# A change to a kernel

A Trainium2 kernel in raw Bass. Each change is traced through the code before it is run; then its result is given, and at the end why.

## The inputs

From the reference program:

~~~python
D_MODEL = 1024
BATCH = 1
SEQ = 512
DEPTH = 2
BLOCK = 128
A_WIDTH = D_MODEL // 2
A_HEAD_DIM = 64
A_HEADS = A_WIDTH // A_HEAD_DIM
A_KV_HEADS = A_HEADS // 4
WINDOW = 128
B_WIDTH = D_MODEL - A_WIDTH
SSM_GROUP = 16
SSM_GROUPS = B_WIDTH // SSM_GROUP
SSM_STATE = 64
DT_MIN = 0.001
DT_MAX = 0.1
C_WIDTH = D_MODEL
C_HEADS = A_HEADS
C_HEAD_DIM = C_WIDTH // C_HEADS
C_KV_HEADS = C_HEADS // 4
IDX_HEADS = 8
IDX_DIM = 64
TOPK_MAX = 256
NUM_BUCKETS = 32
REL_MAX_DIST = 1024
EPS = 1e-6
NEG_INF = -1e30
EVEN_SPLITS = (A_WIDTH, A_KV_HEADS * A_HEAD_DIM, A_KV_HEADS * A_HEAD_DIM, A_WIDTH, B_WIDTH, B_WIDTH)
ODD_SPLITS = (C_WIDTH, C_KV_HEADS * C_HEAD_DIM, C_KV_HEADS * C_HEAD_DIM, C_WIDTH,
              IDX_HEADS * IDX_DIM, IDX_DIM, IDX_HEADS)
N_EVEN = (DEPTH + 1) // 2
N_ODD = DEPTH // 2
HEAD_DIM = 64
N_HEADS_TOTAL = D_MODEL // HEAD_DIM
N_MEM_HEADS = 4
N_MIX_HEADS = N_HEADS_TOTAL - N_MEM_HEADS
D_MIX = N_MIX_HEADS * HEAD_DIM
MEM_TOKENS = 256
D_FF = 2816
def setup_inputs(seed=0):
    out = dict(first_inputs(seed))
    for name, value in second_inputs(seed + 1).items():
        if name != "x":
            out[name + "_2"] = value
    return out
def setup_inputs(seed=0):
    import zlib
    import numpy as np
    out = dict(_drawn_inputs(seed))
    spreads = {}
    factors = {'norm_g': 3.103,
     'ev_q_norm_g': 8.0,
     'ev_k_norm_g': 8.0,
     'ev_sinks': 4.864,
     'ev_ssm_log_dt': 3.827,
     'ev_ssm_a_re': 200.0,
     'ev_ssm_a_im': 3.757,
     'ev_ssm_b_re': 4.757,
     'ev_ssm_b_im': 4.728,
     'ev_ssm_c_re': 4.676,
     'ev_ssm_c_im': 4.864,
     'ev_glu_b': 8.0,
     'od_q_norm_g': 8.0,
     'od_k_norm_g': 8.0,
     'norm_mem_2': 4.65,
     'conv_b_2': 18.815,
     'norm_ffn_2': 3.645,
     'b_forget_2': 54.024}
    for name, (base, spread) in spreads.items():
        noise = np.random.default_rng([zlib.crc32(name.encode()), seed]).standard_normal(out[name].shape)
        drawn = base * np.exp(spread * noise) if base else spread * noise
        out[name] = __import__('jax').numpy.asarray(drawn.astype(out[name].dtype))
    for name, factor in factors.items():
        out[name] = (out[name] * factor).astype(out[name].dtype)
    return out
~~~

## The kernel

This version passes the check below. Parts that the changes do not touch are left out, as marked.

~~~python
import math
from contextlib import ExitStack
import numpy as np
import concourse.bass as bass
from concourse import mybir
F32 = mybir.dt.float32
F32R = mybir.dt.float32r
BF16 = mybir.dt.bfloat16
I32 = mybir.dt.int32
ALU = mybir.AluOpType
ACT = mybir.ActivationFunctionType
P = 128
S = 512
T = S // P
D = 1024
KD = D // P
# ... lines 17 to 20 left out
AH, AD, AKV = 8, 64, 2
CH, CD, CKV = 8, 128, 2
# ... lines 23 to 26 left out
FH, FD = 12, 64
# ... lines 28 to 42 left out
    def at(self, n):
        return self.base + n
# ... lines 45 to 49 left out
    def at(self, n):
        return self.base + n
class Weights:
# ... lines 53 to 78 left out
    def fetch(self, slot, buffer, kk, nn, pieces):
        self.arrived[buffer] += 16 * len(pieces) * (kk * nn // PIECE if buffer == THIRD else 1)
        self.raws.append((slot, buffer, kk, nn, pieces, self.free[buffer]))
        return self.arrived[buffer]
    def take_slot(self, kk, nn, r, need, lo_by_pool, hi_by_act):
        n = len(self.slots)
        self.slots.append((kk, nn, r, need))
        self.lo_by_pool.append(int(lo_by_pool))
        self.hi_by_pool.append(int(not hi_by_act))
# ... lines 88 to 261 left out
def block_kernel(nc, t, out):
    ctx = ExitStack()
    with ctx:
# ... lines 265 to 269 left out
        def wide(w, c0, width, kd=KD):
            first = len(W.slots)
            for c in range(c0, c0 + width, 256):
                n = min(256, c0 + width - c)
                W.add(kd, n, [(0, tiles(w, 0, kd)[:, :, c:c + n])])
            return first
# ... lines 276 to 283 left out
        AW, CW, FW = AH * AD, CH * CD, FH * FD
        u0 = AW + 256 + 512
        w_ev_u = [wide(ev, u0, 128), wide(ev, u0 + 128, 128), wide(ev, u0 + 256, 256)]
        w_ev_q = wide(ev, 0, AW)
        w_ev_k = len(W.slots)
        W.add(KD, 2 * AD, [(0, tiles(ev, 0, KD)[:, :, AW:AW + 2 * AD])])
        w_ev_ga = [wide(ev, AW + 256, 256), 0]
        w_ev_v = wide(ev, AW + 128, 128)
        w_ev_ga[1] = wide(ev, AW + 512, 256)
        w_ev_gb = [wide(ev, AW + 256 + 1024, 256), wide(ev, AW + 256 + 1280, 128), 0]
# ... lines 294 to 296 left out
        w_ev_gb[2] = wide(ev, AW + 256 + 1408, 128)
        w = deep(t["ev_w_out"][0], 0, KD)
        w_ev_out = [[w, w + 1], [w + 2, w + 3]]
        w_od_qi = [wide(od, 2 * CW + 512, 256), 0]
        w_od_ki = len(W.slots)
        ki0 = 2 * CW + 512 + IH * ID
        W.add(KD, ID + IH, [(0, tiles(od, 0, KD)[:, :, ki0:ki0 + ID + IH])])
        w_od_qi[1] = wide(od, 2 * CW + 512 + 256, 256)
        w_od_k = wide(od, CW, 256)
        w_od_q = wide(od, 0, CW)
        w_od_v = wide(od, CW + 256, 256)
        w_od_gate = wide(od, CW + 512, CW)
        def deep_half(w, half, k_first, k_tiles):
            first = len(W.slots)
            for k in range(k_first, k_first + k_tiles, 4):
                kk = min(4, k_first + k_tiles - k)
                W.add(kk, 512, [(0, tiles(w, k, kk)[:, :, half * 512:half * 512 + 512])])
            return first
        w_od_out = [deep_half(t["od_w_out"][0], 0, 0, KD), 0]
        w_mem_k, w_mem_v, w_q, w_k, w_v, w_qm, w_out = ([0, 0] for _ in range(7))
        PARTS = ((0, 6), (6, 8), (14, 8))
        w_up, w_down = {}, {}
        for layer in range(2):
            w_mem_k[layer] = wide(t["w_mem_kv_2"][layer], 0, 256)
            w_mem_v[layer] = wide(t["w_mem_kv_2"][layer], 256, 256)
        w_od_out[1] = deep_half(t["od_w_out"][0], 1, 0, KD)
        for layer in range(2):
            w_in = (fox, dil)[layer]
            w_q[layer], w_k[layer], w_v[layer] = [0] * 3, [0] * 3, [0] * 3
            w_q[layer][0] = wide(w_in, 0, 256)
# ... lines 327 to 334 stand in the diff
                w_v[layer][i] = wide(w_in, 2 * FW + 256 * i, 256)
            w_out[layer] = deep(t["w_out_2"][layer], 0, KD)
            for part, (u0, units) in enumerate(PARTS):
                w_up[layer, part] = len(W.slots)
                down = tiles(t["w_down_2"][layer], u0, units)
                quarters = {f"{odd + 1}{half + 1}": down[:, odd::2, half * 512:half * 512 + 512] for odd in range(2) for half in range(2)}
                up = tiles(t["w_up_2"][layer], 0, KD)
                for i in range(u0, u0 + units):
                    if i == u0 + units - 2:
                        arrived_12 = W.add_first_quarter(units // 2, quarters["12"])
                    W.add(KD, 256, [(0, up[:, :, i * P:(i + 1) * P]), (P, up[:, :, DFF + i * P:DFF + (i + 1) * P])], i >= SPLIT, part > 0 and i == u0)
                w_down[layer, part] = W.add_group(units // 2, quarters, arrived_12)
        h = sb("h", [P, T, D])
        h_at = nc.sbuf_base - T * D * 4
        x_hi = sb("x_hi", [P, KD, S], F32R)
        x_lo = sb("x_lo", [P, KD, S], F32R)
        col = sb("col", [P, C_COLS])
        ident = sb("ident", [P, P])
        head_sum = sb("head_sum", [P, 3])
        head_sel32, head_sel = sb("head_sel32", [LO + FH, FH]), sb("head_sel", [LO + FH, FH], F32R)
        eps_col = sb("eps_col", [P, 1])
        pih_col = sb("pih_col", [P, 1])
        neg_sink = sb("neg_sink", [P, AH])
        glu_half = sb("glu_half", [P, 16])
        seam_stat = sb("seam_stat", [P, 3, T])
        ps = ctx.enter_context(nc.psum_tensor("ps", [P, 8, 512], F32))
        bias_rows = nc.dram_tensor("bias_rows", [2, AH, BX], F32, kind="Internal")
        decay_rows = nc.dram_tensor("decay_rows", [FH, 7, P], F32, kind="Internal")
        dve_link, act_link = sig("dve_link"), sig("act_link")
# ... lines 364 to 424 left out
        class Seam:
            def __init__(self, out_, gain, banks, normed):
                self.out, self.gain, self.banks, self.normed = out_, gain, banks, normed
                self.rooted, self.inverted, self.scaled = tally("norm_rooted", T), tally("norm_inverted", T), tally("norm_scaled", T)
                self.turned, self.hi_ready, self.x_ready = tally("norm_turned", 8), tally("norm_hi", 8), tally("norm_x", 2 * KD)
# ... lines 430 to 433 left out
            def turn(self, pe, tile):
                pe.wait_ge(self.scaled.s, self.scaled.at(tile + 1))
                for k in range(KD):
                    mm = pe.transpose(self.bank(k)[:, (tile % 2) * P:(tile % 2) * P + P], self.normed[:, tile % 2, k * P:(k + 1) * P],
                                      ident[:, :])
                    if tile % 2 == 1 and k % 2 == 1:
                        mm.then_inc(self.turned.s, 1)
# ... lines 441 to 474 left out
            def scalar(self, act):
                link = linker(act, act_link)
                normed = self.normed
                def scaled(tile):
                    act.wait_ge(self.out.added.s, self.out.added.at(4 + tile + 1))
                    if tile >= 2:
                        act.wait_ge(self.turned.s, self.turned.at(4 if tile == 3 else 1))
# ... lines 482 to 487 left out
                def hi(half):
                    for k in range(4, KD):
                        act.wait_ge(self.turned.s, self.turned.at(4 * half + k // 2 + 1))
# ... lines 491 to 497 left out
            def vector(self, dve):
# ... lines 499 to 508 left out
                def high_low(k, half):
                    dve.wait_ge(self.turned.s, self.turned.at(4 * half + k // 2 + 1))
# ... lines 511 to 560 left out
        class Entry(Seam):
            def __init__(self, gain, banks, normed, arrived):
                self.gain, self.banks, self.normed = gain, banks, normed
                self.rooted, self.inverted, self.scaled = tally("norm_rooted", T), tally("norm_inverted", T), tally("norm_scaled", T - 1)
                self.turned, self.hi_ready, self.x_ready = tally("norm_turned", 8), tally("norm_hi", 2 * KD), tally("norm_x", 2 * KD)
                self.arrived, self.second_squared, self.second_scaled = arrived, sem("entry_squared"), sem("entry_scaled")
            def turn_two(self, pe, first):
# ... lines 568 to 570 left out
                for k in range(KD):
# ... lines 572 to 574 left out
                    if k % 2 == 1:
                        mm.then_inc(self.turned.s, 1)
# ... lines 577 to 601 left out
            def scalar(self, act, cols_in):
                link = linker(act, act_link)
                def squared(tile):
                    act.wait_ge(self.arrived[tile], 16)
                    if tile >= 2:
                        act.wait_ge(self.turned.s, self.turned.at(4))
# ... lines 608 to 615 left out
                def hi(half):
                    for k in range(KD):
                        act.wait_ge(self.turned.s, self.turned.at(4 * half + k // 2 + 1))
# ... lines 619 to 661 left out
        class EvenLayer:
# ... lines 663 to 665 left out
            def __init__(self):
# ... lines 667 to 678 left out
                self.inv, self.rows = place("a_inverse", 72, [P, T, LO + FH]), place("a_rows", 86, [LO + FH, S], F32R)
                self.pick = place("a_pick", 30, [LO + FH, FH, AD], F32R)
# ... lines 681 to 718 left out
                self.root_ready, self.inv_turned, self.inv_high, self.inv_split = (
                    tally("head_" + n, 1) for n in ("rooted", "turned", "high", "split"))
                self.inv_ready, self.spread = tally("head_inverted", 2), tally("head_spread", 6)
                self.scaled, self.turned, self.copied, self.summed, self.freed, self.glu_summed = (
                    sem("a_" + n) for n in ("scaled", "turned", "copied", "summed", "freed", "glu_summed"))
# ... lines 724 to 730 left out
                for i, (slot, j) in enumerate(((w_ev_u[0], 0), (w_ev_u[1], 0), (w_ev_u[2], 0), (w_ev_u[2], 1))):
                    b.append((slot, j, 4 + i))
# ... lines 733 to 746 left out
                for i, s in enumerate((-1, 1, 2, 3, 4, 5, 14, 14)):
                    self.gate_fill.setdefault(s, []).append((self.gate_first + i // 2, 4 * (i % 2)))
# ... lines 749 to 795 left out
            def tensor(self, pe):
# ... lines 797 to 875 left out
                def turn_inverse():
                    pe.wait_ge(self.inv_ready.s, self.inv_ready.at(2))
                    for tile in range(T):
                        mm = pe.transpose(ps[0:LO + FH, 6, tile * P:(tile + 1) * P], self.inv[:, tile, :], ident[:, :])
# ... lines 880 to 944 left out
            def attend(self, pe):
# ... lines 946 to 957 left out
                def turn(s):
# ... lines 959 to 969 left out
                    mm.then_inc(self.turned, 1)
# ... lines 971 to 1047 left out
            def scalar(self, act):
                link = linker(act, act_link)
                def evacuate(m, dst, func=ACT.Copy):
                    slot, j, bank = self.units[m]
                    if m < 4:
                        act.wait_ge(W.used, slot + 1)
                    elif self.ends(m):
                        act.wait_ge(W.used, slot + 1)
                    else:
                        act.wait_ge(self.block_done, self.told(m))
                    act.activation(dst, ps[:, bank, :], func).then_inc(self.evacuated, 1)
# ... lines 1059 to 1093 left out
                def evacuate_t(j):
                    evacuate(self.unit("t", j), self.bt[:, j // 2, j % 2, :])
                def evacuate_q(i):
                    evacuate(self.q_unit(i), self.q[:, i, :])
# ... lines 1098 to 1128 left out
                act.activation(self.pick[:, :, :], head_sel32[:, :].unsqueeze(2).to_broadcast([LO + FH, FH, AD]), ACT.Copy)
                evacuate(17, self.ga[0][:, :])
# ... lines 1131 to 1136 left out
                act.activation(self.rows[:, :], ps[0:LO + FH, 6, :], ACT.Copy).then_inc(self.inv_high.s, 1)
                spread_c(4)
                evacuate(18, self.ga[1][:, :])
                evacuate(19, self.tm[:, :, :, :].rearrange("p k d n -> p (k d n)"))
# ... lines 1141 to 1143 left out
                evacuate(20, self.vt)
                evacuate(21, self.ga[2][:, :])
# ... lines 1146 to 1148 left out
                evacuate(22, self.ga[3][:, :])
                act.wait_ge(self.y_made, 1)
                evacuate(23, self.v[:, :, :].rearrange("p t d -> p (t d)"))
# ... lines 1152 to 1159 left out
            def soft(self, act):
# ... lines 1161 to 1170 left out
                def copy(s):
# ... lines 1172 to 1176 left out
                    act.wait_ge(self.turned, s + 1)
# ... lines 1178 to 1233 left out
            def vector(self, dve):
# ... lines 1235 to 1394 left out
                dve.tensor_tensor(self.rows[LO:LO + FH, :], ps[LO:LO + FH, 6, :], self.rows[LO:LO + FH, :].bitcast(F32),
# ... lines 1396 to 1405 left out
            def weigh(self, dve):
                link = linker(dve, dve_link)
                def logits(s):
# ... lines 1409 to 1413 left out
                    for e in range(2):
                        hd, u = 2 * pair + e, (2 * s + e) % 4
                        if s >= 2:
                            dve.wait_ge(self.turned, s - 1)
# ... lines 1418 to 1505 left out
        def at(name, kb, shape, dt=F32):
            return at_a(name, 10 + kb, shape, dt)
        class OddLayer:
# ... lines 1509 to 1518 left out
            def __init__(self, seam, out_):
# ... lines 1520 to 1527 left out
                self.inv, self.rows = place("od_inverse", 48.25, [P, T, LO + FH]), place("od_rows", 70, [LO + FH, S], F32R)
# ... lines 1529 to 1538 left out
                self.root_ready, self.inv_turned, self.inv_high, self.inv_split = (
                    tally("head_" + n, 1) for n in ("rooted", "turned", "high", "split"))
                self.inv_ready, self.spread = tally("head_inverted", 2), tally("head_spread", 10)
                self.scored, self.logged, self.expd, self.scaled = (sem("o_" + n) for n in ("scored", "logged", "expd", "scaled"))
                self.turned, self.copied, self.summed, self.freed, self.made = (
                    sem("o_" + n) for n in ("turned", "copied", "summed", "freed", "made"))
# ... lines 1545 to 1548 left out
                for i, (slot, j) in enumerate(rest):
                    b.append((slot, j, i % 3))
                for i in range(3, 8):
                    b.append((w_od_gate + i // 2, i % 2, 3 if i % 2 else 7))
# ... lines 1553 to 1556 left out
                self.fill = {}
                n = 0
                for u in range(self.OUT[0]):
                    eighths = min(self.FILL[u % T], 4 * KD - n)
                    self.fill[u] = [(self.gate_unit + 4 + i // KD, i % KD) for i in range(n, n + eighths)]
                    n += eighths
                self.ready_at = {m: u for u, pieces in self.fill.items() for m, k in pieces if k == KD - 1}
# ... lines 1564 to 1583 left out
            def tensor(self, pe):
# ... lines 1585 to 1626 left out
                def turn_inverse():
                    pe.wait_ge(self.inv_ready.s, self.inv_ready.at(2))
                    for tile in range(T):
                        mm = pe.transpose(ps[0:LO + FH, 3, tile * P:(tile + 1) * P], self.inv[:, tile, :], ident[:, :])
                    mm.then_inc(self.inv_turned.s, 1)
                def spread(i):
# ... lines 1633 to 1637 left out
                    pe.matmul(ps[:, 4 + i % 4, :], head_sel[:, i:i + 1].to_broadcast([LO + FH, P]), self.rows[:, :],
# ... lines 1639 to 1671 left out
            def attend(self, pe):
# ... lines 1673 to 1685 left out
                def turn(u):
# ... lines 1687 to 1692 left out
                    mm.then_inc(self.turned, 1)
# ... lines 1694 to 1707 left out
                for u in range(n):
# ... lines 1709 to 1711 left out
                    for m, k in self.fill.get(u, ()):
# ... lines 1713 to 1735 left out
            def scalar(self, act):
# ... lines 1737 to 1743 left out
                def evacuate(m, dst, func=ACT.Copy):
                    act.activation(dst, done(m), func).then_inc(self.evacuated, 1)
# ... lines 1746 to 1761 left out
                for m in range(2):
                    evacuate(m, self.qi[:, m, :])
# ... lines 1764 to 1770 left out
                for n in range(24):
                    m = self.ki_unit + 1 + n // 2
                    if n % 2 == 1:
                        i = m - self.k_unit
                        evacuate(m, self.qi[:, m - 1, :] if i < 0 else self.qk[:, i, :])
# ... lines 1776 to 1779 left out
                evacuate(self.v_unit, self.v[:, 0:2, :].rearrange("p t d -> p (t d)"))
# ... lines 1781 to 1783 left out
                evacuate(self.v_unit + 1, self.v[:, 2:4, :].rearrange("p t d -> p (t d)"))
                for i in range(2):
                    evacuate(self.gate_unit + i, self.gate[:, i, :], ACT.Silu)
                act.wait_ge(self.inv_turned.s, self.inv_turned.at(1))
                act.activation(self.rows[:, :], ps[0:LO + FH, 3, :], ACT.Copy).then_inc(self.inv_high.s, 1)
                evacuate(self.gate_unit + 2, self.gate[:, 2, :], ACT.Silu)
# ... lines 1790 to 1792 left out
            def soft(self, act):
# ... lines 1794 to 1799 left out
                def copy(u):
# ... lines 1801 to 1803 left out
                    act.wait_ge(self.turned, u + 1)
# ... lines 1805 to 1819 left out
            def vector(self, dve):
# ... lines 1821 to 1856 left out
                dve.memset(self.inv[:, :, LO + 10:LO + FH], 0.0)
# ... lines 1858 to 1860 left out
                dve.tensor_tensor(self.rows[LO:LO + FH, :], ps[LO:LO + FH, 3, :], self.rows[LO:LO + FH, :].bitcast(F32),
# ... lines 1862 to 1868 left out
            def weigh(self, dve):
                link = linker(dve, dve_link)
                def logits(u):
                    hd, qb = self.steps[u]
                    w = (qb + 1) * P
                    if u >= 4:
                        dve.wait_ge(self.turned, u - 3)
# ... lines 1876 to 1939 left out
        class Memory:
            def __init__(self, X, Y, open_):
# ... lines 1942 to 1947 left out
                self.turned, self.hi_ready, self.ready = tally("norm_turned", 4), tally("norm_hi", 4), tally("norm_x", 2 * KD)
# ... lines 1949 to 1956 left out
            def scalar(self, act):
# ... lines 1958 to 1966 left out
                for k in range(4, KD):
                    act.wait_ge(self.turned.s, self.turned.at(k // 2 + 1))
# ... lines 1969 to 1977 left out
            def tensor(self, pe):
                pe.wait_ge(self.scaled.s, self.scaled.at(2))
                for k in range(KD):
                    for i in range(2):
                        mm = pe.transpose(self.bank(k)[:, i * P:(i + 1) * P], self.tiles[:, i, k * P:(k + 1) * P], ident[:, :])
                    if k % 2 == 1:
                        mm.then_inc(self.turned.s, 1)
# ... lines 1985 to 2000 left out
                            pe.wait_ge(self.open.added.s, self.open.added.at(j + 1))
                        else:
                            pe.wait_ge(self.evacuated, j + 1)
                        hi, lo = W.parts(slot)
                        for k in range(KD):
                            if j == 0:
                                pe.wait_ge(self.ready.s, self.ready.at(KD * l + k + 1))
                            x = [v[l][:, k, :] for v in (self.hi, self.lo)]
                            o = ps[:, self.X[j], 0:MT]
                            if j < 2:
                                mm = product(pe, o, [v[:, k, j * P:(j + 1) * P] for v in (hi, lo)], x, k == 0, k == KD - 1, False)
                            else:
                                mm = product(pe, o, [v[:, k, :] for v in (hi, lo)], [v[:, (j - 2) * P:(j - 1) * P] for v in x],
                                             k == 0, k == KD - 1, True)
                        mm.then_inc(self.block_done if j % 2 == 0 else W.used, 1)
            def inverses(self, dve):
                for i in range(2):
                    dve.wait_ge(self.rooted.s, self.rooted.at(i + 1))
                    dve.reciprocal(seam_stat[:, 2, i:i + 1], seam_stat[:, 1, i:i + 1]).then_inc(self.inverted.s, 1)
            def vector(self, dve):
                link = linker(dve, dve_link)
                for l in range(2):
                    for k in range(KD):
                        if l == 1 or k < 4:
                            dve.wait_ge(self.turned.s, self.turned.at(k // 2 + 1))
                            link(dve.tensor_scalar(self.hi[l][:, k, :], self.bank(k), self.gain(l, k), None, ALU.mult))
                        else:
                            dve.wait_ge(self.hi_ready.s, self.hi_ready.at(2 if k < 6 else 4))
# ... lines 2029 to 2040 stand in the diff
                self.v = at(name + "v", 24, [P, T, FH * FD])
                self.qm = at(name + "qm", 36, [P, 2, S])
                self.o_hi, self.o_lo = at(name + "o_hi", 0, [P, 6, S], F32R), at(name + "o_lo", 12, [P, 6, S], F32R)
                self.m_hi, self.m_lo = at(name + "m_hi", 36, [P, 2, S], F32R), at(name + "m_lo", 40, [P, 2, S], F32R)
                self.PT = at(name + "PT", 48, [P, 2, T, S])
                self.L = at(name + "L", 64, [P, 4, S])
                self.stat = soft_stat
                if layer == 0:
                    self.c32 = at("cum32", 44, [FH, S])
                    self.fz, self.fa = at("forget_logit", 74, [FH, S]), at("forget_soft", 76, [FH, S])
                    self.b_f = at("b_f", 78.5, [FH, 1])
                    self.decay = [at(f"decay{i}", kb, [P, 7 - i // 3, P]) for i, kb in enumerate((44, 72, 75.5, 79))]
                    self.first_block = [x[:, 6, :] for x in self.decay[0:3]] + [at("decay3_0", 47.5, [P, P])[:, :]]
                    self.tables_in, self.soft_ready, self.cum_ready = sem("forget_in"), sem("forget_soft"), sem("cum_ready")
                    self.decays_stored, self.decays_in = sem("decays_stored"), [sem(f"decays_in{i}") for i in range(2)]
                else:
                    self.tmp, self.mask = at("rope_tmp", 44, [P, 2, S]), at("dilated_mask", 72, [P, S])
                    self.cos, self.sin = at("rope_cos", 74, [P, S]), at("rope_sin", 76, [P, S])
                    self.tables_in, self.swapped, self.swap_free, self.roped = (sem(n) for n in ("rope_in", "swapped", "swap_free", "roped"))
                n = 2 * self.N
                self.scored, self.logged, self.expd, self.scaled = (tally("mix_" + x, n) for x in ("scored", "logits", "probs", "scaled"))
                self.turned, self.copied = tally("mix_turned", n), tally("mix_copied", n)
                self.summed, self.freed = tally("mix_values", 16), tally("mix_freed", 8)
                wq, wk, wv, wqm = w_q[layer], w_k[layer], w_v[layer], w_qm[layer]
                b = []
# ... lines 2066 to 2084 stand in the diff
                turned(wq[2], q_, 4)
                turned(wk[2], k_, 4)
                tokens(wv[2], 2)
                self.blocks = b
                self.evacuated = tally("mix_evacuated", len(b))
                last_of = [m == len(b) - 1 or b[m + 1][0] != b[m][0] for m in range(len(b))]
                self.ends = last_of
                self.told = [sum(not e for e in last_of[4:m + 1]) for m in range(len(b))]
                self.block_done = tally("mix_block", self.told[-1])
                self.made = {}
                for m, (slot, kind, j, _, _) in enumerate(b):
                    self.made[slot, j] = m
                self.fill = []
                for m in range(self.prelude, len(b)):
                    if b[m][1] == "tokens":
                        self.fill.append((m, 0, KD))
                    else:
                        self.fill += [(m, 0, KD // 2), (m, KD // 2, KD)]
                self.steps = [(i, p, qb) for i, p in enumerate(self.SEQ) for qb in range(T)]
                self.swaps, self.turned_by_act = {}, {}
                self.rope_tiles = []
                if layer == 1:
                    for i in range(2):
                        self.rope_tiles += [(q_, i, self.made[wq[0], i]), (k_, i, self.made[wk[0], i])]
                    for i in (1, 2):
                        for dst, w in ((q_, wq), (k_, wk)):
                            for j in range(2):
                                m = self.made[w[i], j]
                                step = [f[0] for f in self.fill].index(m) + 1
                                self.swaps[step] = len(self.rope_tiles)
                                self.turned_by_act[m] = len(self.rope_tiles)
                                self.rope_tiles.append((dst, 2 * i + j, m))
# ... lines 2117 to 2131 left out
            def head(self, p, e):
                r = slice(64 * e, 64 * e + 64)
                if isinstance(p, str):
                    j = int(p[1])
                    c = 128 * j + 64 * e
                    return self.qm[r, j, :], km[self.layer][r, j, :], lambda kb: vm[self.layer][:, kb, c:c + 64]
# ... lines 2138 to 2145 left out
            def dense(self, pe, m, k0, k1):
# ... lines 2147 to 2149 left out
                        pe.wait_ge(W.split_done, W.nth(slot))
                    before = [i for i in range(m) if self.blocks[i][3] == bank]
                    if before:
                        pe.wait_ge(self.evacuated.s, self.evacuated.at(before[-1] + 1))
                hi, lo = W.parts(slot)
                for k in range(k0, k1):
                    if kind == "tokens":
                        mm = product(pe, ps[:, bank, 0:256], [v[:, k, :] for v in (hi, lo)], [v[:, k, j * P:(j + 1) * P] for v in xs],
                                     k == 0, k == KD - 1, True)
                    else:
                        mm = product(pe, ps[:, bank, :], [v[:, k, j * P:(j + 1) * P] for v in (hi, lo)], [v[:, k, :] for v in xs],
                                     k == 0, k == KD - 1, False)
                if k1 == KD:
                    mm.then_inc(W.used if self.ends[m] else self.block_done.s, 1)
            def tensor(self, pe):
                layer, out_ = self.layer, self.out
                def scores(s):
                    i, p, qb = self.steps[s]
                    if self.column(p, qb):
                        return
                    if qb == 0:
                        if isinstance(p, str):
                            j = int(p[1])
                            pe.wait_ge(self.evacuated.s, self.evacuated.at(self.made[w_qm[layer], j] + 1))
                            pe.wait_ge(memory.evacuated, 4 * layer + 4)
                        elif layer == 0:
                            pe.wait_ge(self.evacuated.s, self.evacuated.at(self.made[w_k[layer][p // 2], p % 2] + 1))
                        else:
# ... lines 2178 to 2184 stand in the diff
                    for b in blocks:
                        c, w = self.column(p, b), self.keys(p, b) * P
                        for e in range(2):
                            q_, k_, _ = self.head(p, e)
                            pe.matmul(ps[:, e, c:c + w], q_[:, b * P:(b + 1) * P], k_[:, 0:w], start=b == qb, stop=True,
# ... lines 2190 to 2197 stand in the diff
                            pe.wait_ge(self.copied.s, self.copied.at(2 * (s - 1) + e + 1))
                        for i in range(self.keys(p, qb)):
                            mm = pe.transpose(ps[:, 2 + e, i * P:(i + 1) * P], self.L[:, (2 * s + e) % 4, i * P:(i + 1) * P], ident[:, :])
                        mm.then_inc(self.turned.s, 1)
                def values(i):
                    p = self.SEQ[i]
                    mem = isinstance(p, str)
                    if not mem:
                        pe.wait_ge(self.evacuated.s, self.evacuated.at(self.made[w_v[layer][p // 2], T - 1] + 1))
                    pe.wait_ge(self.copied.s, self.copied.at(2 * T * (i + 1)))
                    if i >= 1:
                        pe.wait_ge(self.freed.s, self.freed.at(i))
                    kt = 2 if mem else T
                    for kb in range(kt):
                        a = 0 if mem else kb * P
                        for e in range(2):
                            mm = pe.matmul(ps[64 * e:64 * e + 64, 4, a:S], self.head(p, e)[2](kb), self.PT[:, e, kb, a:S],
                                           start=kb == 0, stop=kb == kt - 1, skip_group_check=True)
                            if kb == kt - 1:
                                mm.then_inc(self.summed.s, 1)
                for m in range(4, self.prelude):
                    self.dense(pe, m, 0, KD)
                if layer == 0:
                    self.dense(pe, *self.fill[0])
                scores(0)
                if layer == 1:
                    self.dense(pe, *self.fill[0])
                for s in range(self.N):
                    if s + 1 < self.N:
                        scores(s + 1)
                    if s + 1 < len(self.fill):
                        self.dense(pe, *self.fill[s + 1])
# ... lines 2230 to 2256 left out
            def scalar(self, act):
# ... lines 2258 to 2265 left out
                def evacuate(m):
                    slot, kind, j, bank, dst = self.blocks[m]
                    if m < 4:
                        act.wait_ge(W.used, slot + 1)
                    elif self.ends[m]:
                        act.wait_ge(W.used, slot + 1)
                    else:
                        act.wait_ge(self.block_done.s, self.block_done.at(self.told[m]))
                    if kind == "forget":
                        act.wait_ge(self.tables_in, 16)
                        act.activation(self.fz[:, :], ps[0:FH, bank, :], ACT.Identity, bias=self.b_f[:, 0:1]).then_inc(self.evacuated.s, 1)
                        act.wait_ge(self.evacuated.s, self.evacuated.at(m + 1))
                        link(act.activation(self.fa[:, :], self.fz[:, :], ACT.Abs))
                        link(act.activation(self.fa[:, :], self.fa[:, :], ACT.Exp, scale=-1.0))
                        act.activation(self.fa[:, :], self.fa[:, :], ACT.Ln, bias=1.0).then_inc(self.soft_ready, 1)
                    else:
                        if m in self.turned_by_act:
                            swap(self.turned_by_act[m], ps[:, bank, :])
                        act.activation(dst, ps[:, bank, 0:dst.shape[1]], ACT.Copy).then_inc(self.evacuated.s, 1)
                def probs(s):
                    _, p, qb = self.steps[s]
                    w = self.keys(p, qb) * P
                    for e in range(2):
                        u = (2 * s + e) % 4
                        act.wait_ge(self.logged.s, self.logged.at(2 * s + e + 1))
                        act.activation(self.L[:, u, 0:w], self.L[:, u, 0:w], ACT.Exp, scale=-1.0, bias=self.stat[:, u, 0:1],
                                       accum_out=self.stat[:, u, 1:2]).then_inc(self.expd.s, 1)
                def copy(s):
                    i, p, qb = self.steps[s]
                    n = self.keys(p, qb)
                    if i >= 1 and qb == 0:
                        act.wait_ge(self.summed.s, self.summed.at(2 * i))
                    for e in range(2):
                        act.wait_ge(self.turned.s, self.turned.at(2 * s + e + 1))
                        act.activation(self.PT[:, e, 0:n, qb * P:(qb + 1) * P],
                                       ps[:, 2 + e, 0:n * P].rearrange("p (k q) -> p k q", q=P), ACT.Copy).then_inc(self.copied.s, 1)
                def store_decays():
                    act.wait_ge(self.cum_ready, 1)
                    for i0, n, k0 in ((0, 3, 0), (3, 2, 2), (5, 1, 1), (6, 1, 0)):
                        act.dma_start(decay_rows[:, i0:i0 + n, :], self.c32[:, k0 * P:(k0 + n) * P].rearrange("h (k x) -> h k x", x=P)).then_inc(
                            self.decays_stored, 16)
                def load_decays(p):
                    for hd in (2 * p, 2 * p + 1):
                        dst, row = self.decay[hd % 4], decay_rows[hd:hd + 1, :, :]
                        n = dst.shape[1]
                        act.dma_start(dst[:, :, :], row[:, 0:n, :].to_broadcast([P, n, P])).then_inc(self.decays_in[p % 2], 16)
                        if n == 6:
# ... lines 2313 to 2324 stand in the diff
                        swap(m - 1, dst[:, tile, :])
                probs(0)
# ... lines 2327 to 2333 stand in the diff
                    copy(s)
            def vector(self, dve):
                link, layer = linker(dve, dve_link), self.layer
                def mask_decay(hd):
                    p, x = hd // 2, self.decay[hd % 4]
                    dve.wait_ge(self.decays_in[p % 2], self.pair_sent(p))
                    diagonal = causal[:, 3 * P:4 * P]
                    dve.tensor_tensor(self.first_block[hd % 4], self.first_block[hd % 4], diagonal, ALU.add)
                    dve.tensor_tensor(x[:, 5, :], x[:, 5, :], diagonal, ALU.add)
                    link(dve.tensor_tensor(x[:, 2:6:2, :], x[:, 2:6:2, :], diagonal.unsqueeze(1).to_broadcast([P, 2, P]), ALU.add))
                def by_decay(hd, qb):
                    x = self.decay[hd % 4]
                    if qb == 0:
                        return self.first_block[hd % 4], 1
                    if qb == 1:
                        return x[:, 0:6:5, :], 2
                    if qb == 2:
                        return x[:, 0:3, :].rearrange("p k n -> p (k n)"), 1
                    return x[:, 0:6, :].rearrange("p (a b) n -> p a (b n)", a=2)[:, :, 0:2 * P], 2
                def logits(s):
                    _, p, qb = self.steps[s]
                    w = self.keys(p, qb) * P
                    bias = causal[:, 0:w] if isinstance(p, str) else None if layer == 0 else by_x(self.mask, qb, w)
                    for e in range(2):
                        u, parts = (2 * s + e) % 4, 1
                        if layer == 0 and not isinstance(p, str):
                            bias, parts = by_decay(2 * p + e, qb)
                        by_part = lambda x: x if parts == 1 else x.rearrange("p (a x) -> p a x", a=parts)
                        if s >= 2:
                            dve.wait_ge(self.turned.s, self.turned.at(2 * (s - 2) + e + 1))
# ... lines 2364 to 2367 left out
                                                 op0=ALU.add, op1=ALU.min, accum_out=self.stat[:, u, 0:1]).then_inc(self.logged.s, 1)
                def scaled(s):
                    _, p, qb = self.steps[s]
                    w = self.keys(p, qb) * P
                    for e in range(2):
                        u = (2 * s + e) % 4
                        dve.wait_ge(self.expd.s, self.expd.at(2 * s + e + 1))
                        link(dve.reciprocal(self.stat[:, u, 2:3], self.stat[:, u, 1:2]))
                        dve.tensor_scalar(self.L[:, u, 0:w], self.L[:, u, 0:w], self.stat[:, u, 2:3], None, ALU.mult).then_inc(self.scaled.s, 1)
                def finish(i):
                    p = self.SEQ[i]
                    dve.wait_ge(self.summed.s, self.summed.at(2 * (i + 1)))
                    hi, lo = self.out.operand(6 + int(p[1]) if isinstance(p, str) else p)
                    link(dve.tensor_copy(hi, ps[:, 4, :]))
                    dve.tensor_tensor(lo, ps[:, 4, :], hi.bitcast(F32), ALU.subtract).then_inc(self.freed.s, 1)
                def rope(i):
                    dst, tile, m = self.rope_tiles[i]
                    x, tmp = dst[:, tile, :], self.tmp[:, i % 2, :]
                    dve.wait_ge(self.swapped, i + 1)
                    dve.wait_ge(self.evacuated.s, self.evacuated.at(m + 1))
                    dve.tensor_tensor(tmp, ps[:, 5, :], self.sin[:, :], ALU.mult).then_inc(self.swap_free, 1)
                    link(dve.tensor_tensor(x, x, self.cos[:, :], ALU.mult))
                    dve.wait_ge(self.swap_free, i + 1)
                    dve.tensor_tensor(x, x, tmp, ALU.add).then_inc(self.roped, 1)
                if layer == 0:
                    fz, fa, c32 = self.fz, self.fa, self.c32
                    dve.wait_ge(self.soft_ready, 1)
                    link(dve.scalar_tensor_tensor(fz[:, :], fz[:, :], 0.0, fa[:, :], ALU.min, ALU.subtract))
                    link(dve.memset(fa[:, :], 1.0))
# ... lines 2397 to 2404 stand in the diff
                    for i in range(4):
                        rope(i)
                logits(0)
                for s in range(self.N):
                    scaled(s)
                    if s + 1 < self.N:
                        logits(s + 1)
                    if layer == 0 and s in self.MASKS:
                        mask_decay(self.MASKS[s])
                    if s in self.swaps:
                        rope(self.swaps[s])
                    if s % T == 1 and s > T:
                        finish(s // T - 1)
                finish(7)
                for tile in range(T):
                    self.out.add(dve, 0, tile)
        class Down:
            OPERAND = {"1": 0, "2": 1, "4": 2, "5": 3, "6": 4, "7": 5, "3": 6}
            TARGET = {"X1": (0, 0), "Z": (0, 0), "Y5": (1, 1), "X6": (0, 1), "X7": (1, 0), "X7b": (1, 1), "Y3": (0, 1), "W": (1, 0)}
            READS = ("X1", "X1", "Y5", "Y5", "Z", "X6", "Z", "X6", "X7", "X7b", "Y3", "X7", "X7b", "Y3", "W", "W")
            class Added:
                LAST = (("Z", 0), ("Z", 1), ("X7b", 0), ("X7b", 1), ("Y3", 0), ("Y3", 1), ("W", 0), ("W", 1))
                def __init__(self, down):
                    self.s, self.down = down.read.s, down
                def at(self, n):
                    return self.down.taken(*self.LAST[n - 1])
            def __init__(self, group, a_hi, a_lo, pairs, n, first_ready, pair_ready, freed, u0, j0):
                self.group, self.a, self.n, self.u0, self.j0 = group, (a_hi, a_lo), n, u0, j0
                self.bank = {c: 2 * pairs[(n - 4 + i) % 4] for i, c in enumerate("XYZW")}
# ... lines 2434 to 2526 left out
        class ConvFFN:
            PAIRS = ((1, 2, 0, 3), (1, 0, 2, 3), (2, 1, 0, 3))
            def __init__(self, layer):
# ... lines 2530 to 2532 left out
                for part, (_, n) in enumerate(PARTS):
                    kb = 7 * n // 2
                    self.a.append([at(f"{name}a{part}_{x}", i * kb, [P, n // 2, 7, 2 * P], F32R) for i, x in enumerate(("hi", "lo"))])
# ... lines 2536 to 2772 left out
        memory = Memory((3, 7, 0, 1), (2, 4, 5, 6), od_out)
        mixers, ffns = [], []
        for layer in range(2):
            mixers.append(Mixer(layer))
            ffns.append(ConvFFN(layer))
# ... lines 2778 to 2781 left out
        with stage() as b:
            @b.sync
            def _(sp):
# ... lines 2785 to 2789 left out
                sp.wait_ge(odd.turned, len(odd.steps))
# ... lines 2791 to 2848 left out
def constants():
# ... lines 2850 to 2870 left out
    sel_twice = np.zeros((LO + FH, FH), f)
    sel_twice[0:FH] = sel_twice[LO:LO + FH] = np.eye(FH, dtype=f)
# ... lines 2873 to 2905 left out
~~~

## The check

Each version is built for the chip and then run in the instruction-level simulator with its race detector on. The run must end, and the outputs must be finite and agree with the reference within bounds. A version can fail by a data race, a semaphore race, a deadlock, NaN or inf, wrong values, a read of memory that it has not written, or a refusal by the build. The simulator fills memory that was never written with NaN and refuses most reads of bytes that still belong to an earlier tile.

## Change 1, to the kernel above

~~~diff
--- before.py
+++ after.py
@@ -327,8 +327,11 @@
             w_k[layer][0] = wide(w_in, FW, 256)
             if layer == 0:
                 w_forget = wide(w_in, 3 * FW, P)
+            if layer == 0:
+                w_qm[layer] = wide(w_in, 3 * FW + FH, 256)
             w_v[layer][0] = wide(w_in, 2 * FW, 256)
-            w_qm[layer] = wide(w_in, 3 * FW + (FH if layer == 0 else 0), 256)
+            if layer == 1:
+                w_qm[layer] = wide(w_in, 3 * FW, 256)
             for i in range(1, 3):
                 w_q[layer][i] = wide(w_in, 256 * i, 256)
                 w_k[layer][i] = wide(w_in, FW + 256 * i, 256)
@@ -2029,12 +2032,12 @@
                         dve.scalar_tensor_tensor(self.lo[l][:, k, :], self.bank(k), self.gain(l, k), self.hi[l][:, k, :].bitcast(F32),
                                                  ALU.mult, ALU.subtract).then_inc(self.ready.s, 1)
         class Mixer:
-            SEQ = (0, 1, "m0", "m1", 2, 3, 4, 5)
+            SEQS = (("m0", "m1", 0, 1, 2, 3, 4, 5), (0, 1, "m0", "m1", 2, 3, 4, 5))
             N = 8 * T
-            LOADS = {3: 2, 7: 3, 19: 4, 23: 5}
-            MASKS = {1: 2, 2: 3, 13: 4, 14: 5, 17: 6, 18: 7, 21: 8, 22: 9, 25: 10, 26: 11}
+            LOADS = {3: 0, 4: 1, 11: 2, 15: 3, 19: 4, 23: 5}
+            MASKS = {5: 0, 6: 1, 9: 2, 10: 3, 13: 4, 14: 5, 17: 6, 18: 7, 21: 8, 22: 9, 25: 10, 26: 11}
             def __init__(self, layer):
-                self.layer = layer
+                self.layer, self.SEQ = layer, self.SEQS[layer]
                 name = f"mix{layer}_"
                 q_, k_ = (at(name + n, kb, [P, 6, S]) for n, kb in (("q", 0), ("k", 12)))
                 self.q, self.k = q_, k_
@@ -2066,19 +2069,22 @@
                 for slot, dst, bank in ((wq[0], q_, 4), (wk[0], k_, 6)):
                     for j in range(2):
                         b.append((slot, "turned", j, bank + j, dst[:, j, :]))
-                if layer == 0:
-                    b.append((w_forget, "forget", 0, 0, None))
-                for tile in range(T):
-                    b.append((wv[0], "tokens", tile, 1 + tile, self.v[:, tile, 0:256]))
-                self.prelude = len(b)
-                self.first_v = self.prelude - T
                 def turned(slot, dst, j0):
                     for j in range(2):
                         b.append((slot, "turned", j, 6 + j, dst[:, j0 + j, :]))
                 def tokens(slot, i):
                     for tile in range(T):
                         b.append((slot, "tokens", tile, 6 + tile % 2, self.v[:, tile, 256 * i:256 * i + 256]))
-                turned(wqm, self.qm, 0)
+                if layer == 0:
+                    b.append((w_forget, "forget", 0, 0, None))
+                    turned(wqm, self.qm, 0)
+                    self.prelude = len(b)
+                    tokens(wv[0], 0)
+                else:
+                    for tile in range(T):
+                        b.append((wv[0], "tokens", tile, 1 + tile, self.v[:, tile, 0:256]))
+                    self.prelude = len(b)
+                    turned(wqm, self.qm, 0)
                 turned(wq[1], q_, 2)
                 turned(wk[1], k_, 2)
                 tokens(wv[1], 1)
@@ -2178,7 +2184,7 @@
                             place = [(id(d), tile) for d, tile, _ in self.rope_tiles].index((id(self.k), p))
                             pe.wait_ge(self.roped, place + 1)
                     if s == 0:
-                        pe.wait_ge(self.evacuated.s, self.evacuated.at(self.first_v + 1))
+                        pe.wait_ge(self.evacuated.s, self.evacuated.at(5))
                     else:
                         pe.wait_ge(self.logged.s, self.logged.at(2 * s))
                     blocks = (qb, qb + 1) if qb < T - 1 and self.column(p, qb + 1) else (qb,)
@@ -2190,8 +2196,8 @@
                                       skip_group_check=True).then_inc(self.scored.s, 1)
                 def turn(s):
                     _, p, qb = self.steps[s]
-                    if s == 0:
-                        pe.wait_ge(self.evacuated.s, self.evacuated.at(self.first_v + 3))
+                    if s == 0 and layer == 1:
+                        pe.wait_ge(self.evacuated.s, self.evacuated.at(self.prelude - 1))
                     for e in range(2):
                         pe.wait_ge(self.scaled.s, self.scaled.at(2 * s + e + 1))
                         if s >= 1:
@@ -2313,12 +2319,6 @@
                             act.dma_start(self.first_block[hd % 4], row[:, 6, :].to_broadcast([P, P])).then_inc(self.decays_in[p % 2], 16)
                 for m in range(self.prelude):
                     evacuate(m)
-                    if self.layer == 0 and m == self.first_v:
-                        store_decays()
-                    if self.layer == 0 and m == self.first_v + 1:
-                        act.wait_ge(self.decays_stored, 64)
-                        load_decays(0)
-                        load_decays(1)
                     if self.layer == 1 and 1 <= m < 5:
                         dst, tile, made = self.rope_tiles[m - 1]
                         act.wait_ge(self.evacuated.s, self.evacuated.at(max(made, 1) + 1))
@@ -2327,7 +2327,11 @@
                 for s in range(self.N):
                     if s + 1 < self.N:
                         probs(s + 1)
+                        if self.layer == 0 and s == 0:
+                            store_decays()
                         if self.layer == 0 and s + 1 in self.LOADS:
+                            if s + 1 == 3:
+                                act.wait_ge(self.decays_stored, 64)
                             load_decays(self.LOADS[s + 1])
                     if s + 1 < len(self.fill) and self.fill[s + 1][2] == KD:
                         evacuate(self.fill[s + 1][0])
@@ -2397,8 +2401,6 @@
                     link(dve.tensor_tensor_scan(c32[:, :], fa[:, :], fz[:, :], 0.0, ALU.mult, ALU.add))
                     dve.tensor_scalar(c32[:, :], c32[:, :], -FD ** 0.5, None, ALU.mult).then_inc(self.cum_ready, 1)
                     dve.wait_ge(causal_in, 16)
-                    mask_decay(0)
-                    mask_decay(1)
                 else:
                     dve.wait_ge(self.tables_in, 48)
                     dve.wait_ge(causal_in, 32)
~~~

### Trace

1. The diff, hunk by hunk.
 - Layer 0 weight slots: `w_qm` (256 columns at `3 * FW + FH`) moves ahead of `w_v[0]`; layer 1 keeps its order.
 - `SEQS` per layer: layer 0 runs m0, m1, then pairs 0 to 5. `LOADS` and `MASKS` are renumbered.
 - Layer 0 block list: forget (bank 0), qm (banks 6, 7), prelude ends, then v0 tokens (banks 6, 7). Layer 1 keeps its list.
 - The first scores wait for `evacuated.at(5)`; the first turn waits only in layer 1.
 - `store_decays` and `load_decays` leave the ACT prelude for the step loop.
 - `mask_decay(0)` and `mask_decay(1)` leave the DVE prologue.

2. Slots. Layer 0 now adds q0, k0, forget, qm, v0, and the blocks consume them in that order. qm and v0 are both KD x 256, so slot shapes by index are unchanged. `W.used >= slot + 1` for forget follows k0's completion. The order closes.

3. Layer 0 block numbers. m=0..3 are q0, k0 in banks 4, 5, 6, 7; m=4 is forget in bank 0; m=5, 6 are qm in banks 6, 7; `prelude` = 7. m=7..10 are v0 in banks 6, 7, 6, 7. Then q1, k1 are 11..14, v1 15..18, q2, k2 19..22, v2 23..26. `len(b)` = 27. `told[5]` = 1, `told[6]` = 1, `told[7]` = 2, `told[8]` = 3; `block_done` follows these numbers.

4. Do scores(0) hit an occupied bank? They write banks 0 and 1. Bank 0 held forget, m=4, and `evacuated.at(5)` covers it. In layer 1, m=4 is v tile 0 in bank 1, covered by the same count. Operand qm[0] is m=5, covered by `made[w_qm[layer], j] + 1` = 6; km is guarded by `memory.evacuated`. Transposes use banks 2 and 3, which no layer 0 block uses; in layer 1 `self.prelude - 1` = 7, which covers m=6 in bank 3. Closed.

5. Decay buffers. decay0 (44 to 47.5 KiB) overlays c32 (44 to 46), decay1 (72 to 75.5) overlays fz (74 to 76), and decay2 (75.5 to 79) overlays fz's end, fa and b_f. Could a load overwrite c32 early? `store_decays` waits for `cum_ready`, then before `load_decays(0)` ACT waits for `decays_stored` 64, four DMAs of 16. The last readers of fz and fa precede `cum_ready` on DVE, and b_f was read before `evacuated.at(5)`. Closed.

6. Reuse of decay. Pair p occupies steps 8+4p to 11+4p. Pair 2 loads at 11, after `probs(11)` waited for `logged.at(24)`, so pair 0's logits have finished. Pair 3 at 15 follows pair 1's last step 15; pair 4 at 19 follows pair 2; pair 5 at 23 follows pair 3. Masks 0 and 1 run at 5 and 6, before logits(8), which is issued at s=7. Masks 2 and 3 at 9 and 10 precede logits(12); masks 10 and 11 at 25 and 26 precede logits(28). `causal_in` is still waited for before logits(0). The renumbering is consistent.

7. Fill list for layer 0. A tokens block gives one entry: `self.fill.append((m, 0, KD))`. So fill[0] = (7, 0, 8), fill[1] = (8, 0, 8), fill[2] = (9, 0, 8), fill[3] = (10, 0, 8), fill[4] = (11, 0, 4). In the old list fill[0] was the first half of a qm block, with k1 = 4. The total is 4+8+4+8+4 = 28 entries. PE runs fill[0] before scores(0) by `self.dense(pe, *self.fill[0])`, then fill[s+1] in the loop.

8. Who evacuates m=7? ACT's prelude is `for m in range(self.prelude): evacuate(m)`, which is m=0..6. Next is `probs(0)`, then the loop with `if s + 1 < len(self.fill) and self.fill[s + 1][2] == KD: evacuate(self.fill[s + 1][0])`. At s=0 that is fill[1], hence m=8; at s=1, m=9; at s=26, fill[27], m=26. Index 0 is never visited. Line numbering places `probs(0)` directly after the prelude loop and the step loop directly after `probs(0)`, so no call hides there. Block 7 is never evacuated.

9. Consequence for counts. `evacuated` is 7 after the prelude and 8 after evacuate(8). dense(9), bank 6, has its last earlier user m=7 and waits for at(8); evacuate(8) meets it, and block 7's bank is overwritten unread. dense(10) waits for at(9), met by evacuate(9). dense(12) waits for at(11), met by evacuate(11). Each later wait needs one extra evacuation, which only needs an already issued block, so middle trips proceed without a PSUM overlap.

10. Consequence for data. `self.v[:, 0, 0:256]` is not written in layer 0. values(2), pair 0, waits for `made[w_v[0][0], 3] + 1` = 11, satisfied by evacuate(11), and then reads v tile 0: whatever an earlier stage left at that address. Since `at` overlays fixed addresses, the content is probably finite stale data; nothing printed shows the simulator stopping there for certain.

11. Last trip. Total evacuations in layer 0: 7 + 19 (m=8..26) = 26. values for pair 4 waits for `self.made[w_v[layer][p // 2], T - 1] + 1` = 26 + 1 = 27, relative to the tally's base. ACT has no more evacuations in layer 0. PE stops there, so `summed` and `turned` stay short, and DVE `logits` and ACT `copy` then stop behind it. Layer 1's increments need PE first. The cycle is closed on every schedule.

12. Weighing. The hang at at(27) is certain. The stale v tile read comes earlier and would be a refused read if the simulator tracks ownership of overlaid raw tensors, or wrong values that are never compared because the run does not end. No race was found in steps 4 to 6. The forecast is a deadlock in mixer layer 0, with the stale read as the main alternative.

Verdict before the run: it deadlocks (chance of passing: 3 in 100).

### Result

The version read memory that it had not written, or went out of bounds.

~~~text
RuntimeError: Attempt to read data for sbuf tensor mix0_v_142 (id: 119) accessed memory that's potentially conflicting with
  - m_lo1_139 (line 1508, 
~~~

## Trying a fix

Steps 8 and 10 found it: `mix0_v_142` (id 119) keeps tile 0 unwritten because block 7 is never evacuated, so the values matmul likely reads bytes still owned by `m_lo1_139`, placed at line 1508. The message is cut there. A full `fill[0]` needs its evacuation.

~~~diff
--- before.py
+++ after.py
@@ -2324,4 +2324,6 @@
                         act.wait_ge(self.evacuated.s, self.evacuated.at(max(made, 1) + 1))
                         swap(m - 1, dst[:, tile, :])
+                if self.fill[0][2] == KD:
+                    evacuate(self.fill[0][0])
                 probs(0)
                 for s in range(self.N):
~~~

PE issues block 7 before `scores(0)` and needs from ACT only `evacuated.at(6)`, which the ACT prelude supplies, so the added wait for `block_done` at 2 closes no cycle. Layer 0 now counts 7 + 1 + 19 = 27 evacuations, as the last values need; layer 1 has a half block in `fill[0]` and is unchanged. The remaining risk is an overlay or decay-load fault later in the reordered layer, which the early stop hid; the printed counts show none. Chance of passing: 87 in 100.

The patched version passed the check.

The patched version ran to its end and its outputs agree with the reference, so the read of v tile 0 and the wait for 27 are both met; it was not run on a chip. The patch cures the fault. The added evacuation is work that was missing, not extra order, and the new pair order in layer 0 is kept. The new waits and the moved decay loads passed only together, so none of them is proven alone.

## Why change 1 failed

The rule that decides the case comes from the check: most reads of bytes that still belong to an earlier tile are refused, and this one was. Before the change all four v0 blocks lay in layer 0's prelude, whose loop evacuates every block. `fill[0]` was then the first half of a qm block, with nothing to evacuate, so a loop that starts at `s + 1` missed nothing.

By the code a chip would be harmed too: it would multiply stale bytes, then wait for a 27th evacuation that never comes (not run).

The trace in hindsight. Steps 7 to 9 found the cause; the ranking in steps 10 and 12 went wrong. Step 10 said "nothing printed shows the simulator stopping there for certain", yet the check says the simulator "refuses most reads of bytes that still belong to an earlier tile" and fills unwritten memory with NaN.

That read needs only 11 evacuations, whereas the hang of step 11 needs PE to reach the wait for 27 at pair 4, four pairs later on the same queue. The calls of `values` stand in left-out lines and are taken to follow `SEQ`, so the read is met first on every schedule. Step 12 saw that the read "comes earlier" and still put the hang above it, as if certainty of the hang settled the order. The hang is a second effect of the same omission, and the patched version has neither.

To carry over. When a change alters which block is entry 0 of a list whose consumer loop starts at index `s + 1`, check who consumes entry 0. When that leaves a buffer unwritten and a counter short, and the read and the wait stand on one queue, compare the count needed by the first read with the count at which the waits stop being met.
